# A change to a kernel

A Trainium2 kernel in Tile. Each change is traced through the code before it is run; then its result is given, and at the end why.

## The inputs

From the reference program:

~~~python
D_MODEL = 1024
BATCH = 1
SEQ = 256
DEPTH = 2
N_MIXERS = 2
N_HEADS = 16
HEAD_DIM = D_MODEL // N_HEADS
MOBA_BLOCK = 256
MOBA_TOPK = 3
Q_CHUNK = 32
ROPE_THETA = 10000.0
CONV_WIDTH = 3
D_FF = 2816
RMS_EPS = 1e-6
NEG_INF = -1e30
N_CONV_LAYERS = (DEPTH + 1) // 2
N_ATTN_LAYERS = DEPTH // 2
kernel_name = "hybrid_shortconv_moba_convffn"
_drawn_inputs = setup_inputs
def setup_inputs(seed: int = 0) -> dict:
    key = jax.random.key(seed)
    ks = jax.random.split(key, 16)
    D = D_MODEL
    f32 = jnp.float32
    def nrm(k, shape, scale):
        return jax.random.normal(k, shape, dtype=f32) * scale
    return {
        "x": nrm(ks[0], (BATCH, SEQ, D), 1.0),
        "mix_norm": 1.0 + nrm(ks[1], (DEPTH, D), 0.02),
        "sc_w_in": nrm(ks[2], (N_CONV_LAYERS, D, 3 * D), D ** -0.5),
        "sc_w_conv": nrm(ks[3], (N_CONV_LAYERS, CONV_WIDTH, D), CONV_WIDTH ** -0.5),
        "sc_w_out": nrm(ks[4], (N_CONV_LAYERS, D, D), D ** -0.5),
        "moba_w_qkv": nrm(ks[5], (N_ATTN_LAYERS, D, 3 * D), D ** -0.5),
        "moba_w_o": nrm(ks[6], (N_ATTN_LAYERS, D, D), D ** -0.5),
        "ffn_norm": 1.0 + nrm(ks[7], (DEPTH, D), 0.02),
        "ffn_w_up": nrm(ks[8], (DEPTH, D, 2 * D_FF), D ** -0.5),
        "ffn_w_conv": nrm(ks[9], (DEPTH, CONV_WIDTH, 2 * D_FF), CONV_WIDTH ** -0.5),
        "ffn_w_down": nrm(ks[10], (DEPTH, D_FF, D), D_FF ** -0.5),
        "final_norm": 1.0 + nrm(ks[11], (D,), 0.02),
    }
def setup_inputs(seed=0):
    import zlib
    import numpy as np
    out = dict(_drawn_inputs(seed))
    spreads = {}
    factors = {'ffn_norm': 3.469, 'final_norm': 2.827}
    for name, (base, spread) in spreads.items():
        noise = np.random.default_rng([zlib.crc32(name.encode()), seed]).standard_normal(out[name].shape)
        drawn = base * np.exp(spread * noise) if base else spread * noise
        out[name] = __import__('jax').numpy.asarray(drawn.astype(out[name].dtype))
    for name, factor in factors.items():
        out[name] = (out[name] * factor).astype(out[name].dtype)
    return out
~~~

## The kernel

This version passes the check below. Lines that stand in the diff are not repeated here, as marked.

~~~python
from contextlib import ExitStack
import numpy as np
import concourse.bass as bass
import concourse.tile as tile
from concourse import mybir
from concourse._compat import with_exitstack
F32 = mybir.dt.float32
F32R = mybir.dt.float32r
AF = mybir.ActivationFunctionType
ALU = mybir.AluOpType
P = 128
D = 1024
T = 256
DFF = 2816
NH = 16
HD = 64
ND = D // P
NF = DFF // P
# ... lines 19 to 34 stand in the diff
    for layer in range(2):
        if layer == 1:
            plan += [("v", h, c) for h in range(2) for c in range(4)]
            for p in range(ND):
                plan += [("q", p), ("k", p)]
            plan += [("o", p) for p in range(ND)]
        for j in range(NF):
            plan += [("up", layer, 0, j), ("up", layer, 1, j)]
            if j >= LAG_FFN:
                plan.append(("down", layer, j - LAG_FFN))
        plan += [("down", layer, j) for j in range(NF - LAG_FFN, NF)]
    return plan
# ... lines 47 to 130 stand in the diff
            S.activation(xh, xslice(m), AF.Copy, scale=gain(i, m))
            V.scalar_tensor_tensor(
# ... lines 133 to 150 stand in the diff
            E.matmul(ps[:, 0, :], ones, nm.acc[:, h, :], start=h == 0, stop=h == 1)
        if cols:
            for t in range(2):
                for h in range(2):
                    E.matmul(
                        ps[:, 1, t : t + 1],
                        nm.acc[:, h, t * P : (t + 1) * P],
                        ones[:, 0:1],
                        start=False,
                        stop=h == 1,
                        skip_group_check=True,
                    )
        n = T + 2 if cols else T
        rms = ap_.tile([P, T + 2], F32, name=f"rms{i}", tag="rms", bufs=1)
        ss = ps.rearrange("p a t -> p (a t)")[:, :n]
        mean = ap_.tile([P, T + 2], F32, name=f"mean{i}", tag="mean", bufs=1)
        V.tensor_scalar(mean[:, :n], ss, 1.0 / D, EPS, op0=ALU.mult, op1=ALU.add)
        S.activation(rms[:, :n], mean[:, :n], AF.Sqrt)
        nm.r = ap_.tile([P, T + 2], F32, name=f"rstd{i}", tag="rstd", bufs=2)
        V.reciprocal(nm.r[:, :n], rms[:, :n])
# ... lines 171 to 199 stand in the diff
        def add(self, key, a, first, last, ms=range(ND)):
            wh, wl = unit(key)
            for m in ms:
                s = slice(m * P, (m + 1) * P)
                passes(
                    self.b[m // 2][:, m % 2, :],
                    (wh[:, s], wl[:, s]),
                    a,
# ... lines 208 to 293 stand in the diff
            wh, wl = unit(("v", half, c))
            for k2 in range(2):
                k = 2 * c + k2
                s = slice(k2 * 512, (k2 + 1) * 512)
                for t in range(2):
                    ts_ = slice(t * P, (t + 1) * P)
                    dst = vps[t].rearrange("p a t -> p (a t)")
                    kw = {"skip_group_check": True}
# ... lines 302 to 417 stand in the diff
            )
        (nc.sync if pair % 2 else nc.scalar).dma_start(out[:, 2 * pair : 2 * pair + 2, :], o)
def shape_constants():
    half = HD // 2
    inv = np.float32(10000.0) ** (-np.arange(half, dtype=np.float32) / np.float32(half))
    ang = np.arange(T, dtype=np.float32)[:, None] * inv.astype(np.float32)[None, :]
    cos, sin = np.cos(ang).T, np.sin(ang).T
    c4 = np.concatenate([cos] * 4, 0)
    s4 = np.concatenate([-sin, -sin, sin, sin], 0)
    scale = np.float32(HD**-0.5)
    ropes = np.stack([c4 * scale, s4 * scale, c4, s4], 1).astype(np.float32)
    masks = np.zeros((P, P + T + 2), np.float32)
    masks[:, :P] = np.eye(P)
    row, col = np.arange(P)[:, None], np.arange(P)[None, :]
    masks[:, 2 * P : 3 * P] = np.where(col <= row, 0.0, NEG)
    for h in range(2):
        masks[:, P + T + h] = (np.arange(P) // 32) % 2 == h
    return ropes, masks
def kernel(**inputs):
    import concourse.bacc as bacc
    from concourse.bass_utils import run_bass_kernel_spmd
    a = {k: np.asarray(v) for k, v in inputs.items()}
    def columns(w, c):
        return w[:, c].reshape(ND, P, len(c)).transpose(1, 0, 2)
    def head_columns(base, p):
        h = base + 2 * p * HD + np.arange(2 * HD).reshape(2, 2, HD // 2)
# ... lines 444 to 449 stand in the diff
            return a["sc_w_out"][0][key[2] * P : (key[2] + 1) * P]
        if kind == "up":
            return columns(a["ffn_w_up"][key[1]], key[2] * DFF + key[3] * P + np.arange(P))
        if kind == "down":
            return a["ffn_w_down"][key[1]][key[2] * P : (key[2] + 1) * P]
        if kind == "v":
            w = a["moba_w_qkv"][0][:, 2 * D + key[1] * 512 : 2 * D + (key[1] + 1) * 512]
            return w.reshape(ND, P, 512)[2 * key[2] : 2 * key[2] + 2].transpose(1, 0, 2)
# ... lines 458 to 481 stand in the diff
    }
    arrays = {k: np.ascontiguousarray(v) for k, v in arrays.items()}
    nc = bacc.Bacc("TRN2", target_bir_lowering=False, num_devices=1)
    args = [
        nc.dram_tensor(n, v.shape, mybir.dt.from_np(v.dtype), kind="ExternalInput").ap()
        for n, v in arrays.items()
    ]
    args.append(nc.dram_tensor("out", (P, ND, T), F32, kind="ExternalOutput").ap())
    with tile.TileContext(nc) as tc:
        trunk(tc, *args)
    r = run_bass_kernel_spmd(nc, [arrays], core_ids=[0])
    got = np.asarray(r.results[0]["out"])
    return np.ascontiguousarray(got.transpose(2, 1, 0).reshape(1, T, D))
~~~

## The check

Each version is built for the chip and then run in the instruction-level simulator with its race detector on. The run must end, and the outputs must be finite and agree with the reference within bounds. A version can fail by a data race, a semaphore race, a deadlock, NaN or inf, wrong values, a read of memory that it has not written, or a refusal by the build. The simulator fills memory that was never written with NaN and refuses most reads of bytes that still belong to an earlier tile. Tile gives a tile its slot at its first write; tiles of one tag take their slots in the order in which the code first writes them, while other ready work may be reordered; a deadlock over slots is found when the kernel is built. The race detector takes semaphore waits and drains, with what follows from them, as order. Queue order serves between TensorE's matmuls and transposes, except in the row-tile case below; on another engine it does not order a compute instruction's write after an earlier compute instruction's read, whatever the distance. It also counts as data races, when nothing orders them, two engines on one PSUM bank and 32-partition quadrant, reads included; two matmuls from different row tiles of one tiling mode into one bank and quadrant; and two Pool instructions in which different Q7 cores both read or both write the same 16 partitions, the cores being counted from each operand's start partition. A wait on an engine's compute instruction covers its earlier compute instructions. Most reads of SBUF or PSUM bytes last written under another tensor's name are refused, padding included.

## Change 1, to the kernel above

~~~diff
--- before.py
+++ after.py
@@ -19,16 +19,21 @@
 EPS = 1e-6
 NEG = -1e30
 U = 1024
+U0 = 3 * 2 * P
 LAG_MIX = 2
-LAG_FFN = 3
-CHUNK = 2
+LAG_FFN = 4
 NG = 5
+LOADS = 5
+SPLITS = 5
+AHEAD = 3
 NBIG = 10
-NT = 8
+NT = 10
+NPS = 7
 def weight_plan():
-    plan = []
+    plan = [("first", q) for q in range(4)]
     for j in range(ND):
-        plan += [("in", 0, 1, j), ("in", 0, 2, j), ("in", 0, 0, j)]
+        if j:
+            plan += [("in", 0, 1, j), ("in", 0, 2, j), ("in", 0, 0, j)]
         if j >= LAG_MIX:
             plan.append(("out", 0, j - LAG_MIX))
     plan += [("out", 0, j) for j in range(ND - LAG_MIX, ND)]
@@ -47,84 +52,109 @@
 PLAN = weight_plan()
 INDEX = {k: i for i, k in enumerate(PLAN)}
 NU = len(PLAN)
-CHUNKS = [(0, 1), (1, 1), (2, 1), (3, 1)]
-while CHUNKS[-1][0] + CHUNKS[-1][1] < NU:
-    _s = CHUNKS[-1][0] + CHUNKS[-1][1]
-    CHUNKS.append((_s, min(CHUNK, NU - _s)))
-CHUNK_OF = {}
-for _c, (_s, _n) in enumerate(CHUNKS):
-    for _i in range(_n):
-        CHUNK_OF[_s + _i] = (_c, _i)
+WIDTH = [U0 if k[0] == "first" else U for k in PLAN]
+CHUNKS = [[0], [1], [2], [3], [4]]
+while CHUNKS[-1][-1] + 1 < NU:
+    _s = CHUNKS[-1][-1] + 1
+    CHUNKS.append(list(range(_s, min(_s + 2, NU))))
+CHUNK_OF = {u: (c, sum(WIDTH[v] for v in us if v < u)) for c, us in enumerate(CHUNKS) for u in us}
+CHUNK_WIDTH = [sum(WIDTH[u] for u in us) for us in CHUNKS]
+CHUNK_START = [P * sum(CHUNK_WIDTH[:c]) for c in range(len(CHUNKS))]
+class InOrder:
+    def __init__(self, tc, engine):
+        self.tc, self.engine, self.last = tc, engine, None
+    def __getattr__(self, name):
+        f = getattr(self.engine, name)
+        def call(*args, **kw):
+            r = f(*args, **kw)
+            if self.last is not None:
+                self.tc.add_manual_dep(
+                    r.ins,
+                    self.last.name,
+                    mybir.DependencyInfo(
+                        mybir.DependencyClass.NoSync, mybir.DependencyReason.DATA
+                    ),
+                    reason="issue order",
+                )
+            self.last = r.ins
+            return r
+        return call
 @with_exitstack
-def trunk(ctx: ExitStack, tc: tile.TileContext, x, wall, small, ropes, masks, out):
+def trunk(ctx: ExitStack, tc: tile.TileContext, x, wall, gains, small, ropes, masks, out):
     nc = tc.nc
-    V, S, G, E = nc.vector, nc.scalar, nc.gpsimd, nc.tensor
+    V, S, G, E = (InOrder(tc, e) for e in (nc.vector, nc.scalar, nc.gpsimd, nc.tensor))
     cp = ctx.enter_context(tc.tile_pool(name="cp", bufs=1))
-    wp = ctx.enter_context(tc.tile_pool(name="wp", bufs=3))
+    wp = ctx.enter_context(tc.tile_pool(name="wp", bufs=LOADS))
     ap_ = ctx.enter_context(tc.tile_pool(name="act", bufs=2))
     pp = ctx.enter_context(tc.tile_pool(name="pp", bufs=4, space=bass.MemoryType.PSUM))
     xt = [cp.tile([P, 2, T], F32, name=f"xt{i}") for i in range(4)]
-    sm = cp.tile([P, NG * ND + 3 * ND + 2 * 3 * 2 * NF], F32, name="sm")
+    gn_c = cp.tile([P, NG * ND], F32, name="gn_c")
+    sm = cp.tile([P, 3 * ND + 2 * 3 * 2 * NF], F32, name="sm")
     rope_c = cp.tile([P, 4, T], F32, name="rope_c")
     mk = cp.tile([P, P + T + 2], F32, name="mk")
     ones = cp.tile([P, P], F32, name="ones")
     def gain(i, m):
-        return sm[:, i * ND + m : i * ND + m + 1]
+        return gn_c[:, i * ND + m : i * ND + m + 1]
     def mix_tap(t, j):
-        o = NG * ND + t * ND + j
+        o = t * ND + j
         return sm[:, o : o + 1]
     def ffn_tap(layer, t, half, j):
-        o = NG * ND + 3 * ND + ((layer * 3 + t) * 2 + half) * NF + j
+        o = 3 * ND + ((layer * 3 + t) * 2 + half) * NF + j
         return sm[:, o : o + 1]
     state = {"dma": 0, "split": 0}
     raw, hi, lo = {}, {}, {}
-    def load_chunk(c):
-        s, n = CHUNKS[c]
-        raw[c] = wp.tile([P, n * U], F32, name=f"raw{c}", tag="raw", bufs=5)
-        nc.sync.dma_start(
-            raw[c], wall[s * P * U : (s + n) * P * U].rearrange("(p f) -> p f", p=P)
-        )
-    def split_chunk(c):
-        n = CHUNKS[c][1]
-        hi[c] = wp.tile([P, n * U], F32R, name=f"hi{c}", tag="hi")
-        lo[c] = wp.tile([P, n * U], F32R, name=f"lo{c}", tag="lo")
-        S.activation(hi[c], raw[c], AF.Copy)
-        V.tensor_sub(lo[c], raw[c], hi[c].bitcast(F32))
-    def ahead(u, loads, splits):
-        c = CHUNK_OF[min(u, NU - 1)][0]
-        while state["dma"] < min(len(CHUNKS), c + loads + 1):
-            load_chunk(state["dma"])
-            state["dma"] += 1
-        while state["split"] < min(len(CHUNKS), c + splits + 1):
-            split_chunk(state["split"])
-            state["split"] += 1
+    def load_chunk():
+        c = state["dma"]
+        state["dma"] += 1
+        w = CHUNK_WIDTH[c]
+        raw[c] = wp.tile([P, w], F32, name=f"raw{c}", tag="raw", bufs=LOADS)
+        s = CHUNK_START[c]
+        nc.sync.dma_start(raw[c], wall[s : s + P * w].rearrange("(p f) -> p f", p=P))
+    def split_next():
+        u = state["split"]
+        if u >= NU:
+            return
+        state["split"] += 1
+        c, o = CHUNK_OF[u]
+        while state["dma"] <= min(c + LOADS - 1, len(CHUNKS) - 1):
+            load_chunk()
+        w = WIDTH[u]
+        src = raw[c][:, o : o + w]
+        hi[u] = wp.tile([P, w], F32R, name=f"hi{u}", tag="hi", bufs=SPLITS)
+        lo[u] = wp.tile([P, w], F32R, name=f"lo{u}", tag="lo", bufs=SPLITS)
+        S.activation(hi[u], src, AF.Copy)
+        V.tensor_sub(lo[u], src, hi[u].bitcast(F32))
     def unit(key):
         u = INDEX[key]
-        ahead(u, 4, 1)
-        c, i = CHUNK_OF[u]
-        return hi[c][:, i * U : (i + 1) * U], lo[c][:, i * U : (i + 1) * U]
-    state["dma"] = 1
-    nc.scalar.dma_start(sm, small)
-    for i in range(4):
-        nc.scalar.dma_start(xt[i], x[:, 2 * i : 2 * i + 2, :])
-        if i == 0:
-            load_chunk(0)
-    nc.gpsimd.dma_start(rope_c, ropes)
-    nc.gpsimd.dma_start(mk, masks)
-    ident = mk[:, 0:P]
-    causal1 = mk[:, P : P + T]
-    causal0 = causal1[:, P:T]
-    hmask = [mk[:, P + T + h : P + T + h + 1] for h in range(2)]
-    V.memset(ones, 1.0)
+        while state["split"] <= u:
+            split_next()
+        return hi[u], lo[u]
+    tasks = []
+    def spawn(*gens):
+        tasks.extend(gens)
+    def slot(splits=1):
+        for _ in range(splits):
+            split_next()
+        for g in list(tasks):
+            if next(g, StopIteration) is StopIteration:
+                tasks.remove(g)
     def bank(name, tag="b"):
         return pp.tile([P, 2, T], F32, name=name, tag=tag, bufs=4)
     class Norm:
-        pass
+        def __init__(self):
+            self.xh, self.xl, self.acc = [None] * ND, [None] * ND, None
     def xslice(m):
         return xt[m // 2][:, m % 2, :]
-    def prep(i, pair, nm):
-        if not hasattr(nm, "xh"):
-            nm.xh, nm.xl, nm.acc = [None] * ND, [None] * ND, None
+    def square(i, pair, nm):
+        sq = ap_.tile([P, 2, T], F32, name=f"sq{i}_{pair}", tag="big", bufs=NBIG)
+        S.activation(sq, xt[pair], AF.Square)
+        if pair == 0:
+            nm.acc = sq
+        else:
+            acc = ap_.tile([P, 2, T], F32, name=f"acc{i}_{pair}", tag="big", bufs=NBIG)
+            G.tensor_add(acc, nm.acc, sq)
+            nm.acc = acc
+    def scaled(i, pair, nm):
         for m in (2 * pair, 2 * pair + 1):
             xh = ap_.tile([P, T], F32R, name=f"xh{i}_{m}", tag=f"xh{m}", bufs=1)
             xl = ap_.tile([P, T], F32R, name=f"xl{i}_{m}", tag=f"xl{m}", bufs=1)
@@ -133,18 +163,12 @@
                 xl, xslice(m), gain(i, m), xh.bitcast(F32), op0=ALU.mult, op1=ALU.subtract
             )
             nm.xh[m], nm.xl[m] = xh, xl
+    def prep(i, pair, nm):
+        scaled(i, pair, nm)
         square(i, pair, nm)
-    def square(i, pair, nm):
-        if pair == 0:
-            nm.acc = None
-        sq = ap_.tile([P, 2, T], F32, name=f"sq{i}_{pair}", tag="big", bufs=NBIG)
-        S.activation(sq, xt[pair], AF.Square)
-        if pair == 0:
-            nm.acc = sq
-        else:
-            acc = ap_.tile([P, 2, T], F32, name=f"acc{i}_{pair}", tag="big", bufs=NBIG)
-            G.tensor_add(acc, nm.acc, sq)
-            nm.acc = acc
+    def sqrt_table():
+        t = ap_.tile([P, 1], F32, name="warm", tag="warm", bufs=1)
+        S.activation(t, ones[:, 0:1], AF.Sqrt)
     def finish_norm(i, nm, squared=False, cols=False):
         ps = bank(f"ss{i}")
         for h in range(2):
@@ -171,29 +195,20 @@
         if squared:
             nm.r2 = ap_.tile([P, T], F32, name=f"rstd2{i}", tag="rstd2", bufs=1)
             V.tensor_mul(nm.r2, nm.r[:, :T], nm.r[:, :T])
-    def passes(dst, w, a, start, stop, last=True):
+    def passes(dst, w, a, start, stop):
         wh, wl = w
         ah, al = a
         kw = {"skip_group_check": True}
         E.matmul(dst, wh, ah, start=start, stop=False, **kw)
         E.matmul(dst, wh, al, start=False, stop=False, **kw)
         E.matmul(dst, wl, ah, start=False, stop=stop, **kw)
-    def project(dsts, keys, nm, together=1):
-        ws = [unit(k) for k in keys]
-        cuts = [(0, 6), (6, 8)] if together > 1 else [(0, 8)]
-        for n, group in enumerate([range(len(dsts))] if together > 1 else [[d] for d in range(len(dsts))]):
-            for a, b in cuts:
-                for d in group:
-                    wh, wl = ws[d]
-                    for k in range(a, b):
-                        s = slice(k * P, (k + 1) * P)
-                        passes(
-                            dsts[d],
-                            (wh[:, s], wl[:, s]),
-                            (nm.xh[k], nm.xl[k]),
-                            start=k == 0 and d == 0,
-                            stop=k == 7,
-                        )
+    def project(dst, w, nm, ks=range(ND), start=True):
+        wh, wl = w
+        for k in ks:
+            s = slice(k * P, (k + 1) * P)
+            passes(
+                dst, (wh[:, s], wl[:, s]), (nm.xh[k], nm.xl[k]), start=start and k == 0, stop=k == ND - 1
+            )
     class Accum:
         def __init__(self, name):
             self.b = [bank(f"{name}{i}", tag="a") for i in range(4)]
@@ -208,86 +223,180 @@
                     start=first and m % 2 == 0,
                     stop=last,
                 )
-    def residual(acc, pair):
-        V.tensor_add(xt[pair], xt[pair], acc.b[pair])
+        def finish(self, keys, parts, then):
+            for pair in range(4):
+                for m in (2 * pair, 2 * pair + 1):
+                    for n, (key, a) in enumerate(zip(keys, parts)):
+                        self.add(key, a, False, n == len(keys) - 1, [m])
+                V.tensor_add(xt[pair], xt[pair], self.b[pair])
+                then(pair)
+                if pair % 2:
+                    slot()
+    def split_act(h, l, v):
+        S.activation(h, v, AF.Copy)
+        V.tensor_sub(l, v, h.bitcast(F32))
+    def half_tile(name):
+        return ap_.tile([P, T], F32, name=name, tag="t", bufs=NT)
+    def pair_tile(name):
+        return ap_.tile([P, 2, T], F32, name=name, tag="big", bufs=NBIG)
+    def split_tiles(name):
+        return tuple(
+            ap_.tile([P, T], F32R, name=name + c, tag="ps" + c, bufs=NPS) for c in "hl"
+        )
     def taps(y, src, w):
         S.activation(y, src, AF.Copy, scale=w(2))
         V.scalar_tensor_tensor(y[:, 1:], src[:, : T - 1], w(1), y[:, 1:], op0=ALU.mult, op1=ALU.add)
         V.scalar_tensor_tensor(y[:, 2:], src[:, : T - 2], w(0), y[:, 2:], op0=ALU.mult, op1=ALU.add)
-    def split_act(v, name, tag, bufs):
-        h = ap_.tile([P, T], F32R, name=name + "h", tag=tag + "h", bufs=bufs)
-        l = ap_.tile([P, T], F32R, name=name + "l", tag=tag + "l", bufs=bufs)
-        S.activation(h, v, AF.Copy)
-        V.tensor_sub(l, v, h.bitcast(F32))
-        return h, l
+    nc.scalar.dma_start(gn_c, gains)
+    for i in range(4):
+        nc.scalar.dma_start(xt[i], x[:, 2 * i : 2 * i + 2, :])
+        load_chunk()
+    nc.gpsimd.dma_start(sm, small)
+    nc.gpsimd.dma_start(rope_c, ropes)
+    nc.gpsimd.dma_start(mk, masks)
+    ident = mk[:, 0:P]
+    causal1 = mk[:, P : P + T]
+    causal0 = causal1[:, P:T]
+    hmask = [mk[:, P + T + h : P + T + h + 1] for h in range(2)]
+    V.memset(ones, 1.0)
+    sqrt_table()
     nm = Norm()
-    for pair in range(4):
-        prep(0, pair, nm)
     acc, ys = Accum("mo"), {}
-    for j in range(ND):
-        cv_ps = bank(f"cv{j}")
-        b_ps = bank(f"b{j}")
-        project([cv_ps[:, 0, :], cv_ps[:, 1, :]], [("in", 0, 1, j), ("in", 0, 2, j)], nm)
-        project([b_ps[:, 0, :]], [("in", 0, 0, j)], nm)
-        if j == 0:
-            finish_norm(0, nm, squared=True)
-        cn = ap_.tile([P, T], F32, name=f"cn{j}", tag="t", bufs=NT)
-        cv = ap_.tile([P, T], F32, name=f"cvs{j}", tag="t", bufs=NT)
-        y = ap_.tile([P, T], F32, name=f"y{j}", tag="t", bufs=NT)
-        V.tensor_mul(cn, cv_ps[:, 0, :], nm.r2)
+    def mix_cv(j, cv_ps, out_y):
+        cn, cv, y = (half_tile(f"{n}{j}") for n in ("cn", "cv", "y"))
+        V.tensor_mul(cn, cv_ps[:, 0, :], nm0.r2)
+        yield
         V.tensor_mul(cv, cv_ps[:, 1, :], cn)
+        yield
         taps(y, cv, lambda t: mix_tap(t, j))
-        G.tensor_mul(y, y, nm.r[:, :T])
-        yb = ap_.tile([P, T], F32, name=f"yb{j}", tag="t", bufs=NT)
-        V.tensor_mul(yb, b_ps[:, 0, :], y)
-        ys[j] = split_act(yb, f"ys{j}", "ps", LAG_FFN + 2)
+        G.tensor_mul(y, y, nm0.r[:, :T])
+        out_y.append(y)
+    def mix_b(j, b_ps, in_y):
+        yield
+        yb = half_tile(f"yb{j}")
+        V.tensor_mul(yb, b_ps[:, 0, :], in_y[0])
+        yield
+        ys[j] = split_tiles(f"ys{j}")
+        split_act(*ys[j], yb)
+    nm0 = nm
+    cv_ps, b_ps = bank("cv0"), bank("b0")
+    dsts = (cv_ps[:, 0, :], cv_ps[:, 1, :], b_ps[:, 0, :])
+    for q in range(4):
+        scaled(0, q, nm)
+        wh, wl = unit(("first", q))
+        for k2 in range(2):
+            for i, dst in enumerate(dsts):
+                s = slice((2 * i + k2) * P, (2 * i + k2 + 1) * P)
+                k = 2 * q + k2
+                passes(
+                    dst, (wh[:, s], wl[:, s]), (nm.xh[k], nm.xl[k]), start=k == 0 and i != 1, stop=k == 7
+                )
+    for q in range(4):
+        split_next()
+        square(0, q, nm)
+    finish_norm(0, nm, squared=True)
+    box = []
+    spawn(mix_cv(0, cv_ps, box))
+    slot()
+    spawn(mix_b(0, b_ps, box))
+    for j in range(1, ND):
+        cv_ps, b_ps, box = bank(f"cv{j}"), bank(f"b{j}"), []
+        project(cv_ps[:, 0, :], unit(("in", 0, 1, j)), nm)
+        spawn(mix_cv(j, cv_ps, box))
+        slot()
+        project(cv_ps[:, 1, :], unit(("in", 0, 2, j)), nm, start=False)
+        slot()
+        project(b_ps[:, 0, :], unit(("in", 0, 0, j)), nm)
+        spawn(mix_b(j, b_ps, box))
+        slot()
         if j >= LAG_MIX:
             acc.add(("out", 0, j - LAG_MIX), ys[j - LAG_MIX], j == LAG_MIX, False)
+            slot()
+    while tasks:
+        slot(0)
     nm = Norm()
-    for pair in range(4):
-        for m in (2 * pair, 2 * pair + 1):
-            for j in range(ND - LAG_MIX, ND):
-                acc.add(("out", 0, j), ys[j], False, j == ND - 1, [m])
-        residual(acc, pair)
-        prep(1, pair, nm)
+    acc.finish(
+        [("out", 0, j) for j in (ND - 2, ND - 1)],
+        [ys[j] for j in (ND - 2, ND - 1)],
+        lambda pair: prep(1, pair, nm),
+    )
     def ffn(layer, nm, i, then):
         acc, ps = Accum(f"fo{layer}"), {}
+        gus = {}
+        def half(j, h, gn, y):
+            V.tensor_mul(gn[:, h, :], gus[j][:, h, :], nm.r[:, :T])
+            yield
+            taps(y[:, h, :], gn[:, h, :], lambda t: ffn_tap(layer, t, h, j))
+        def whole(j):
+            gn, y = pair_tile(f"gn{layer}_{j}"), pair_tile(f"gy{layer}_{j}")
+            s, p = half_tile(f"s{layer}_{j}"), half_tile(f"p{layer}_{j}")
+            a = half(j, 0, gn, y)
+            next(a)
+            yield
+            next(a, None)
+            b = half(j, 1, gn, y)
+            next(b)
+            yield
+            S.activation(s, y[:, 0, :], AF.Silu)
+            next(b, None)
+            yield
+            V.tensor_mul(p, s, y[:, 1, :])
+            yield
+            ps[j] = split_tiles(f"ps{layer}_{j}")
+            split_act(*ps[j], p)
         for j in range(NF):
-            gu = bank(f"gu{layer}_{j}")
-            project(
-                [gu[:, 0, :], gu[:, 1, :]],
-                [("up", layer, 0, j), ("up", layer, 1, j)],
-                nm,
-                together=2 if j == 0 else 1,
-            )
+            gu = gus[j] = bank(f"gu{layer}_{j}")
+            wg, wu = unit(("up", layer, 0, j)), unit(("up", layer, 1, j))
             if j == 0:
+                for ks in ((0, 1), (2, 3), (4, 5), (6, 7)):
+                    project(gu[:, 0, :], wg, nm, ks)
+                    project(gu[:, 1, :], wu, nm, ks, start=False)
+                slot()
                 finish_norm(i, nm)
-            gn = ap_.tile([P, 2, T], F32, name=f"gn{layer}_{j}", tag="big", bufs=NBIG)
-            y = ap_.tile([P, 2, T], F32, name=f"gy{layer}_{j}", tag="big", bufs=NBIG)
-            V.tensor_mul(gn, gu, nm.r[:, None, :T].to_broadcast([P, 2, T]))
-            taps(y[:, 0, :], gn[:, 0, :], lambda t: ffn_tap(layer, t, 0, j))
-            taps(y[:, 1, :], gn[:, 1, :], lambda t: ffn_tap(layer, t, 1, j))
-            s = ap_.tile([P, T], F32, name=f"s{layer}_{j}", tag="t", bufs=NT)
-            S.activation(s, y[:, 0, :], AF.Silu)
-            p = ap_.tile([P, T], F32, name=f"p{layer}_{j}", tag="t", bufs=NT)
-            V.tensor_mul(p, s, y[:, 1, :])
-            ps[j] = split_act(p, f"ps{layer}_{j}", "ps", LAG_FFN + 2)
+                spawn(whole(j))
+                slot()
+            else:
+                project(gu[:, 0, :], wg, nm)
+                spawn(whole(j))
+                slot()
+                project(gu[:, 1, :], wu, nm, start=False)
+                slot()
             if j >= LAG_FFN:
                 acc.add(("down", layer, j - LAG_FFN), ps[j - LAG_FFN], j == LAG_FFN, False)
+                slot()
         for j in range(NF - LAG_FFN, NF - 2):
             acc.add(("down", layer, j), ps[j], False, False)
-        for pair in range(4):
-            for m in (2 * pair, 2 * pair + 1):
-                for j in (NF - 2, NF - 1):
-                    acc.add(("down", layer, j), ps[j], False, j == NF - 1, [m])
-            residual(acc, pair)
-            then(pair)
+            slot()
+        while tasks:
+            slot(0)
+        sqrt_table()
+        acc.finish(
+            [("down", layer, j) for j in (NF - 2, NF - 1)],
+            [ps[j] for j in (NF - 2, NF - 1)],
+            then,
+        )
     nm2 = Norm()
     ffn(0, nm, 1, lambda pair: prep(2, pair, nm2))
     nm = nm2
     vz = [cp.tile([P, NH, P], F32, name=f"vz{t}") for t in range(2)]
+    rope = cp.tile([P, 4, T], F32, name="rope")
     for t in range(2):
         G.memset(vz[t], 0.0)
+    def evac_v(half, vps):
+        for t in range(2):
+            src = vps[t].rearrange("p a t -> p (a t)").rearrange("p (h d) -> p h d", d=HD)
+            for e in range(2):
+                S.activation(
+                    vz[t][:, half * 8 + e : half * 8 + 8 : 2, e * HD : (e + 1) * HD],
+                    src[:, e::2, :],
+                    AF.Copy,
+                    scale=nm.r[:, T + t : T + t + 1],
+                )
+            yield
+    def scale_rope():
+        for i in range(4):
+            G.tensor_mul(rope[:, i, :], rope_c[:, i, :], nm.r[:, :T])
+            yield
     for half in range(2):
         vps = [bank(f"v{half}_{t}") for t in range(2)]
         for c in range(4):
@@ -302,116 +411,132 @@
                     E.matmul(dst, nm.xh[k][:, ts_], wh[:, s], start=k == 0, stop=False, **kw)
                     E.matmul(dst, nm.xl[k][:, ts_], wh[:, s], start=False, stop=False, **kw)
                     E.matmul(dst, nm.xh[k][:, ts_], wl[:, s], start=False, stop=k == 7, **kw)
-        if half == 0:
-            finish_norm(2, nm, cols=True)
-            rope = cp.tile([P, 4, T], F32, name="rope")
-            for i in range(4):
-                V.tensor_mul(rope[:, i, :], rope_c[:, i, :], nm.r[:, :T])
-        for t in range(2):
-            src = vps[t].rearrange("p a t -> p (a t)").rearrange("p (h d) -> p h d", d=HD)
-            for e in range(2):
-                S.activation(
-                    vz[t][:, half * 8 + e : half * 8 + 8 : 2, e * HD : (e + 1) * HD],
-                    src[:, e::2, :],
-                    AF.Copy,
-                    scale=nm.r[:, T + t : T + t + 1],
-                )
+            if half == 0 and c == 3:
+                finish_norm(2, nm, cols=True)
+                spawn(scale_rope())
+            if c == 3:
+                spawn(evac_v(half, vps))
+            slot()
     def rotate(dst, ps, ci, tag):
-        rot = ap_.tile([P, T], F32, name=f"rot{tag}", tag="t", bufs=NT)
+        rot, t1 = half_tile(f"rot{tag}"), half_tile(f"t1{tag}")
         S.activation(rot[0:64, :], ps[64:128, :], AF.Copy)
         S.activation(rot[64:128, :], ps[0:64, :], AF.Copy)
-        t1 = ap_.tile([P, T], F32, name=f"t1{tag}", tag="t", bufs=NT)
         V.tensor_mul(t1, ps, rope[:, ci, :])
         G.tensor_mul(rot, rot, rope[:, ci + 1, :])
+        yield
         V.tensor_add(dst, t1, rot)
-    os_ = [None] * ND
-    def qk(p):
-        ps = bank(f"qk{p}")
-        project([ps[:, 0, :], ps[:, 1, :]], [("q", p), ("k", p)], nm)
-        q = ap_.tile([P, T], F32, name=f"q{p}", tag="t", bufs=NT)
-        k = ap_.tile([P, T], F32, name=f"k{p}", tag="t", bufs=NT)
-        rotate(q, ps[:, 0, :], 0, f"q{p}")
-        rotate(k, ps[:, 1, :], 2, f"k{p}")
-        kz = ap_.tile([P, 2, T], F32, name=f"kz{p}", tag="big", bufs=NBIG)
+    os_, qs, kzs, prs = {}, {}, {}, {}
+    def q_task(p, ps):
+        qs[p] = half_tile(f"q{p}")
+        yield from rotate(qs[p], ps[:, 0, :], 0, f"q{p}")
+    def k_task(p, ps):
+        k = half_tile(f"k{p}")
+        yield from rotate(k, ps[:, 1, :], 2, f"k{p}")
+        kz = kzs[p] = pair_tile(f"kz{p}")
         for h in range(2):
             S.activation(kz[:, h, :], k, AF.Copy, scale=hmask[h])
-        return q, kz
-    def scores(p, q, kz):
-        s0 = bank(f"s0_{p}", tag="a")
-        s1 = bank(f"s1_{p}", tag="a")
+    def scores(p):
+        q, kz = qs.pop(p), kzs.pop(p)
+        s0 = bank(f"s0_{p}", tag="a" if p < ND - 1 else "b")
+        s1 = bank(f"s1_{p}", tag="a" if p < ND - 1 else "b")
         E.matmul(s0[:, :, :P], q[:, 0:P], kz[:, :, :P], start=True, stop=True)
         E.matmul(s1, q[:, P:T], kz, start=True, stop=True)
-        mx = ap_.tile([P, 4], F32, name=f"mx{p}", tag="mx")
-        sm0 = ap_.tile([P, 2, T], F32, name=f"sm0_{p}", tag="big", bufs=NBIG)
-        sm1 = ap_.tile([P, 2, T], F32, name=f"sm1_{p}", tag="big", bufs=NBIG)
-        for h in range(2):
-            for t, (src, dst, msk, n) in enumerate(((s0, sm0, causal0, P), (s1, sm1, causal1, T))):
-                V.tensor_tensor_reduce(
-                    dst[:, h, :n], src[:, h, :n], msk, op0=ALU.add, op1=ALU.max, scale=1.0,
-                    scalar=-3.0e38, accum_out=mx[:, 2 * h + t : 2 * h + t + 1],
-                )
-        nmx = ap_.tile([P, 4], F32, name=f"nmx{p}", tag="nmx")
+        spawn(softmax(p, s0, s1))
+    def softmax(p, s0, s1):
+        sm0, sm1 = pair_tile(f"sm0_{p}"), pair_tile(f"sm1_{p}")
+        mx, nmx, sums, inv = (
+            ap_.tile([P, 4], F32, name=f"{n}{p}", tag=n) for n in ("mx", "nmx", "sums", "inv")
+        )
+        parts = [
+            (2 * h + t, src[:, h, :n], dst[:, h, :n], msk)
+            for h in range(2)
+            for t, (src, dst, msk, n) in enumerate(((s0, sm0, causal0, P), (s1, sm1, causal1, T)))
+        ]
+        for c, src, dst, msk in parts:
+            V.tensor_tensor_reduce(
+                dst, src, msk, op0=ALU.add, op1=ALU.max, scale=1.0, scalar=-3.0e38,
+                accum_out=mx[:, c : c + 1],
+            )
         V.tensor_scalar(nmx, mx, -1.0, None, op0=ALU.mult)
-        sums = ap_.tile([P, 4], F32, name=f"sums{p}", tag="sums")
-        for h in range(2):
-            for t, (dst, n) in enumerate(((sm0, P), (sm1, T))):
-                c = 2 * h + t
-                S.activation(
-                    dst[:, h, :n], dst[:, h, :n], AF.Exp, bias=nmx[:, c : c + 1],
-                    accum_out=sums[:, c : c + 1],
-                )
-        inv = ap_.tile([P, 4], F32, name=f"inv{p}", tag="inv")
+        yield
+        for c, _, dst, _ in parts:
+            S.activation(dst, dst, AF.Exp, bias=nmx[:, c : c + 1], accum_out=sums[:, c : c + 1])
+        yield
         V.reciprocal(inv, sums)
-        for h in range(2):
-            for t, (dst, n) in enumerate(((sm0, P), (sm1, T))):
-                c = 2 * h + t
-                V.tensor_scalar(dst[:, h, :n], dst[:, h, :n], inv[:, c : c + 1], None, op0=ALU.mult)
-        return sm0, sm1
-    def attend(p, sm0, sm1):
+        for c, _, dst, _ in parts:
+            V.tensor_scalar(dst, dst, inv[:, c : c + 1], None, op0=ALU.mult)
+        prs[p] = (sm0, sm1)
+    def attend(p):
+        sm0, sm1 = prs.pop(p)
         pts = []
         for h in range(2):
-            pt = bank(f"pt{p}_{h}", tag="a").rearrange("p a t -> p (a t)")
+            pt = bank(f"pt{p}_{h}", tag="a" if p < ND - 2 else "b").rearrange("p a t -> p (a t)")
             E.transpose(pt[:, 0:P], sm0[:, h, 0:P], ident)
             E.transpose(pt[:, P:T], sm1[:, h, 0:P], ident)
             E.transpose(pt[:, T : T + P], sm1[:, h, P:T], ident)
-            pt_sb = ap_.tile([P, 2, T], F32, name=f"ptsb{p}_{h}", tag="big", bufs=NBIG).rearrange("p a t -> p (a t)")[:, : T + P]
+            sb = pair_tile(f"ptsb{p}_{h}").rearrange("p a t -> p (a t)")[:, : T + P]
             if h == 0:
-                S.activation(pt_sb, pt[:, : T + P], AF.Copy)
+                S.activation(sb, pt[:, : T + P], AF.Copy)
             else:
-                V.tensor_copy(pt_sb, pt[:, : T + P])
-            pts.append(pt_sb)
+                V.tensor_copy(sb, pt[:, : T + P])
+            pts.append(sb)
+        return pts
+    def values(p, pts):
         o = bank(f"o{p}")
+        kw = {"skip_group_check": True}
         for h in range(2):
-            E.matmul(o[:, 0, :], vz[0][:, 2 * p + h, :], pts[h][:, 0:T], start=h == 0, stop=False, skip_group_check=True)
-            E.matmul(o[:, 0, P:T], vz[1][:, 2 * p + h, :], pts[h][:, T : T + P], start=False, stop=h == 1, skip_group_check=True)
-        oh = ap_.tile([P, T], F32R, name=f"oh{p}", tag=f"oh{p}", bufs=1)
-        ol = ap_.tile([P, T], F32R, name=f"ol{p}", tag=f"ol{p}", bufs=1)
-        S.activation(oh, o[:, 0, :], AF.Copy)
-        V.tensor_sub(ol, o[:, 0, :], oh.bitcast(F32))
-        os_[p] = (oh, ol)
-    qks, prs = {}, {}
-    for p in range(ND + 2):
-        if p < ND:
-            qks[p] = qk(p)
-        if 0 <= p - 1 < ND:
-            prs[p - 1] = scores(p - 1, *qks.pop(p - 1))
-        if 0 <= p - 2 < ND:
-            attend(p - 2, *prs.pop(p - 2))
+            v0, v1 = vz[0][:, 2 * p + h, :], vz[1][:, 2 * p + h, :]
+            E.matmul(o[:, 0, :], v0, pts[h][:, 0:T], start=h == 0, stop=False, **kw)
+            E.matmul(o[:, 0, P:T], v1, pts[h][:, T : T + P], start=False, stop=h == 1, **kw)
+        os_[p] = tuple(
+            ap_.tile([P, T], F32R, name=f"o{c}{p}", tag=f"o{c}{p}", bufs=1) for c in "hl"
+        )
+        split_act(*os_[p], o[:, 0, :])
+    pts = {}
+    def ready(queue):
+        return [min(queue)] if queue else []
+    for p in range(ND):
+        ps = bank(f"qk{p}")
+        project(ps[:, 0, :], unit(("q", p)), nm)
+        spawn(q_task(p, ps))
+        slot()
+        for i in ready(kzs):
+            scores(i)
+        for i in ready(pts):
+            values(i, pts.pop(i))
+        project(ps[:, 1, :], unit(("k", p)), nm, start=False)
+        spawn(k_task(p, ps))
+        slot()
+        for i in ready(prs):
+            pts[i] = attend(i)
+    slot()
+    for i in ready(kzs):
+        scores(i)
     acc = Accum("ao")
     for p in range(ND - 2):
+        for i in ready(pts):
+            values(i, pts.pop(i))
+        for i in ready(prs):
+            pts[i] = attend(i)
         acc.add(("o", p), os_[p], p == 0, False)
+        slot()
+    while len(os_) < ND:
+        slot(0)
+        for i in ready(prs):
+            pts[i] = attend(i)
+        for i in ready(pts):
+            values(i, pts.pop(i))
     nm = Norm()
-    for pair in range(4):
-        for m in (2 * pair, 2 * pair + 1):
-            for p in (ND - 2, ND - 1):
-                acc.add(("o", p), os_[p], False, p == ND - 1, [m])
-        residual(acc, pair)
-        prep(3, pair, nm)
+    acc.finish(
+        [("o", p) for p in (ND - 2, ND - 1)],
+        [os_[p] for p in (ND - 2, ND - 1)],
+        lambda pair: prep(3, pair, nm),
+    )
     nmf = Norm()
     ffn(1, nm, 3, lambda pair: square(4, pair, nmf))
     finish_norm(4, nmf)
     for pair in range(4):
-        o = ap_.tile([P, 2, T], F32, name=f"of{pair}", tag="big", bufs=NBIG)
+        o = pair_tile(f"of{pair}")
         for m in (2 * pair, 2 * pair + 1):
             V.scalar_tensor_tensor(
                 o[:, m % 2, :], xslice(m), gain(4, m), nmf.r[:, :T], op0=ALU.mult, op1=ALU.mult
@@ -444,6 +569,9 @@
         return h.transpose(1, 0, 2).reshape(-1)
     def weight(key):
         kind = key[0]
+        if kind == "first":
+            w = a["sc_w_in"][0].reshape(4, 2, P, 3, ND, P)[key[1], :, :, :, 0, :]
+            return w[:, :, [1, 2, 0]].transpose(1, 2, 0, 3)
         if kind == "in":
             return columns(a["sc_w_in"][0], key[2] * D + key[3] * P + np.arange(P))
         if kind == "out":
@@ -458,24 +586,21 @@
         if kind in "qk":
             return columns(a["moba_w_qkv"][0], head_columns(D * "qk".index(kind), key[1]))
         return a["moba_w_o"][0][key[1] * P : (key[1] + 1) * P]
-    units = [np.ascontiguousarray(weight(k)).reshape(P, U) for k in PLAN]
+    units = [np.ascontiguousarray(weight(k)).reshape(P, -1) for k in PLAN]
     wall = np.concatenate(
-        [np.concatenate(units[s : s + n], 1).reshape(-1) for s, n in CHUNKS]
+        [np.concatenate([units[u] for u in us], 1).reshape(-1) for us in CHUNKS]
     )
-    g = np.stack(
+    gains = np.stack(
         [a["mix_norm"][0], a["ffn_norm"][0], a["mix_norm"][1], a["ffn_norm"][1], a["final_norm"]]
     )
     small = np.concatenate(
-        [
-            g.reshape(NG * ND, P),
-            a["sc_w_conv"][0].reshape(3 * ND, P),
-            a["ffn_w_conv"].reshape(2 * 3 * 2 * NF, P),
-        ]
+        [a["sc_w_conv"][0].reshape(3 * ND, P), a["ffn_w_conv"].reshape(2 * 3 * 2 * NF, P)]
     ).T
     ropes, masks = shape_constants()
     arrays = {
         "x": a["x"][0].T.reshape(ND, P, T).transpose(1, 0, 2),
         "wall": wall,
+        "gains": gains.reshape(NG * ND, P).T,
         "small": small,
         "ropes": ropes,
         "masks": masks,
~~~

### Trace

1. Hunks in order.
- Constants: LAG_FFN 4, LOADS 5, SPLITS 5, NT 10, NPS 7. The plan gains four "first" units of width 768. Chunks are now lists of units.
- `InOrder` chains every V, S, G and E instruction to the previous one on that engine with a NoSync dependency.
- Gains move to a new tile `gn_c`; the `sm` offsets shift.
- `split_next` splits one unit at a time into tags "hi" and "lo" with bufs=5. `slot` calls it and then steps the generators in `tasks`.
- `scaled` is cut out of `prep`; `sqrt_table` adds tag "warm".
- `project` is rewritten and `Accum.finish` is added. The mixer, FFN, V, rotary and softmax code become tasks.
- Scores and transposes of the last heads take tag "b".
- Host side: the "first" layout, separate `gains`, new packing of `wall`.

2. Gains and small. `gn_c` holds 5*8 columns and is filled by `nc.scalar.dma_start(gn_c, gains)`. `sm` starts at `o = t * ND + j`, and the host concatenation now starts with `sc_w_conv`, 24 rows, which matches `o = 3 * ND + ...`. Both are written before any reader in the code. Closed.

3. "first" units. The host reshapes to (4,2,P,3,ND,P), picks q and output block 0, giving (2,P,3,P), reorders the kinds to [1,2,0], and transposes (1,2,0,3) to (P,3,2,P). The kernel slices `(2 * i + k2) * P`, which is kind i, half k2. The dsts are c, v, b, the same order. Start flags: the c output's first matmul clears cv_ps's bank; the v output (i=1) uses no start, finds clear bits and overwrites. This agrees with the zero-region rule of the Trainium skill's PSUM page. Closed.

4. Raw loads. Do they starve or overrun? `while state["dma"] <= min(c + LOADS - 1, ...)` loads up to chunk c+4 when splitting from chunk c, which takes over chunk c-1's slot. All units of c-1 were split earlier in the code. The sync queue is not chained. Closed.

5. Space, roughly, per partition: raw 40 KiB, hi and lo 40, xh and xl 16, big 20, t 10, ps 14, oh and ol 16, vz 16, two rope tiles 8, xt 8, and a few KiB more. That is near 195 of about 208 KiB; hi and lo shrank from 48. No refusal is seen here.

6. Split lead. Question: can a split be written in S order ahead of the last use of the unit it displaces? With five buffers, unit u needs the release of unit u-5. Let s be units split and c units consumed.
- After the "first" loop: s=4, c=4. Four `split_next()` calls make s=8. The `slot()` after `spawn(mix_cv(0, ...))` makes s=9, so the lead s-c is 5: all buffers are unread units 4 to 8.
- j=1: unit 4 is consumed, then `slot()` splits unit 9 into its buffer. Three projections, three slots. From j=2 `acc.add` is followed by its own slot. Lead 5 stays after each pair of steps.

7. `finish` of the mixer. It consumes out6 and out7, and slots after pairs 1 and 3. At pair 1 the split needs out6's buffer, which pairs 2 and 3 still read. Does this lock? The E matmuls for those pairs write `self.b[pair]`, already held, and read `ys` finished by `while tasks: slot(0)`. They wait on no later S or V instruction, so E passes and out6 is released. A stall, no cycle. Two slots for two units: lead 5.

8. FFN. At j=0 two units and two slots. For j>=1 each project has a slot, each `down` add has one, the tail `range(NF - LAG_FFN, NF - 2)` has two, and `finish` has two. Lead 5 again. The V loop has 8 units and 8 slots (`slot()` stands inside the c loop). The q/k loop has 16 units and 16 slots. So at the end of `for p in range(ND)` the lead is 5, and "hi" holds exactly o0, o1, o2, o3, o4.

9. The line after that loop:
`slot()`
`for i in ready(kzs):`
`    scores(i)`
No unit was consumed since the preceding slot. This call takes `splits=1`, so u is o5, which exists, since the plan goes on to o7 and then layer 1's FFN. `S.activation(hi[u], src, AF.Copy)` needs o0's slot. The readers of o0 are the matmuls of `acc.add(("o", p), ...)` at p=0, later in the code.

10. Question: does E reach those matmuls without S? The task state must be traced.
- p=1, first slot: k0 second step fills kzs[0]; scores(0) spawns softmax 0. Second slot: softmax 0 step 1, k1 step 1.
- p=2, first slot: softmax 0 step 2, kzs[1], scores(1). Second slot: softmax 0 step 3 gives prs[0], attend(0).
- Pattern: at p, scores(p-1) in the first half, attend(p-2) in the second, values(p-3) in the first half.
- p=7: scores(6), values(4); second slot: softmax 5 step 3, q7 step 2, softmax 6 step 1, k7 step 1; attend(5).
- Extra slot: first the o5 split, then softmax 6 step 2 (Exp on S) and k7 step 2, which issues `V.tensor_add(dst, t1, rot)` and `S.activation(kz[:, h, :], k, AF.Copy, scale=hmask[h])`.

So kz7 is written on S after the o5 split. `scores(7)` then issues `E.matmul(s0[:, :, :P], q[:, 0:P], kz[:, :, :P], ...)`, before any o0 matmul in E order.

11. The cycle:
- the S split of o5 waits for the release of o0;
- o0 is released after the E matmuls of `acc.add(("o", 0))`;
- those are chained on E behind the scores(7) matmul;
- scores(7) waits for kz7 on S;
- kz7 is chained on S behind the o5 split.

Could the scheduler move kz7 ahead? `call` adds `add_manual_dep(r.ins, self.last.name, ...)` on every instruction of S and E, so neither order can change. Could o5 take a different slot? Tag "hi" has `bufs=SPLITS`, and o0 to o4 each still have unread matmuls. V is blocked likewise, since `V.tensor_sub(lo[u], ...)` reads hi of o5 and precedes the k7 add.

12. Remaining places. Scores and transposes of the last heads use "b", and the "a" banks are free when "ao" is first written. Later `slot()` calls in the o loop keep the lead at 6, and E's later values and attends again stand before the needed adds. The scale_rope task takes four slots from half 0, c=3, and ends before the first rotation reads `rope`. The elided lines do not bear on the cycle.

13. Forecast. Numbers and flags traced so far hold, and nothing on the page shows an earlier refusal. The unmatched `slot()` after the q/k loop closes a cycle over the "hi" slots through S and E on every schedule, since both orders are fixed. The build's scheduling should report a deadlock.

Verdict before the run: it deadlocks (chance of passing: 8 in 100).

### Result

The version deadlocked.

~~~text
DeadlockException: Deadlock detected!
Tile raw71_4822 (needed by I-4823, InstDMACopy from kernel.py::112) is waiting for a slot of tag 'raw' of pool 'wp' (bufs=5); all of that tag's slots are held by raw66_4235, raw67_4358, raw68_4481, raw69_4604, raw70_4727.
Tile hi128_4769 (needed by I-4771, InstActivation from kernel.py::69) is waiting for a slot of tag 'hi' of pool 'wp' (bufs=5); all of that tag's slots are held by hi123_4483, hi124_4548, hi125_4606, hi126_4671, hi127_4729.
If the tiles on a line above must be live at the same time, raise bufs= for their tag or give some of them another tag.
  line 615, in kernel: with tile.TileContext(nc) as tc:
~~~

## Trying a fix

Steps 9 to 11 found this. hi128 is the split of o5, and hi123 to hi127 are o0 to o4, all unread. The raw71 line follows: raw66 holds units 127 and 128, so it waits for that split. The repair must step tasks there without splitting.

~~~diff
--- before.py
+++ after.py
@@ -510,5 +510,5 @@
         for i in ready(prs):
             pts[i] = attend(i)
-    slot()
+    slot(0)
     for i in ready(kzs):
         scores(i)
~~~

With slot(0) the k7 task still writes kz7 for scores(7), while o5 is split only after the o0 matmuls. Each later slot follows one consumed unit, so the lead stays 5, and acc.finish stalls as in step 7 without a cycle. pt6_1 can take s0_7's bank after the p=0 slot. No tile or byte is added. The remaining risk is a race or wrong value that the build failure hid. Chance of passing: 85 in 100.

The patched version passed the check.

The run confirms that the lone slot caused the deadlock and that nothing behind it fails this check; the patched version was not run on a chip. The patch cures the fault and gives up one early split. "must step tasks there without splitting" is too strong: stepping tasks before `split_next` also puts kz7 first. "Each later slot follows one consumed unit" is too wide: `finish` slots at pair 1 while both units are still read.

## Why change 1 failed

A split that takes the oldest buffer may not precede, on its engine, work that the buffer's last readers wait behind. The rule comes from `bufs=SPLITS` and the orders that `InOrder` fixes, with the message. Before the change, `ahead` ran only from `unit`, so splits advanced only with the unit asked for, and nothing chained S or E to the order of the code.

On a chip. The build stops while the instructions are being ordered, so no program exists and nothing reaches a chip.

The trace in hindsight. The forecast was right. Step 9 decided it by finding the slot with no consumed unit before it, and step 11 closed the ring through S and E. Step 11 also asked whether the scheduler could move kz7 ahead; the build did stop. The "lead at 6" of step 12 is absent from the patched version, where the lead is five again after each slot of the o loop.

To carry over. When a change splits weights ahead into a fixed number of buffers and chains each engine's order, count splits against consumed units at every call. A split must not precede, on its engine, work that the last readers of the buffer it takes wait behind.
